# A change to a kernel

A Trainium2 kernel in Tile for eight cores. Each change is traced through the code before it is run; then its result is given, and at the end why.

## The inputs

From the reference program:

~~~python
D_MODEL = 2048
BATCH = 1
SEQ = 128
DEPTH = 1
DEC_BATCH = 1
DEC_SEQ = 512
PAST_LEN = 256
GRID_W = 64
HEAD_DIM = 128
ATTN_WIDTH = D_MODEL // 2
NA_HEADS = ATTN_WIDTH // HEAD_DIM
POOL_WIDTH = D_MODEL - ATTN_WIDTH
POOL_GROUPS = 4
POOL_GROUP_WIDTH = POOL_WIDTH // POOL_GROUPS
POOL_WINDOWS = (2, 4, 8, 16)
MIX_WIDTH = ATTN_WIDTH + POOL_WIDTH
IN_WIDTH = 3 * ATTN_WIDTH + POOL_WIDTH
WIN_R_MAX = 8
WIN_C = 16
STRIP_C = 2 * WIN_C
Q_BLOCK = 128
D_FF = ((8 * D_MODEL + 3 * 256 - 1) // (3 * 256)) * 256
EPS = 1e-6
NEG = -1e30
kernel_name = "hybrid_natten_poolmix_flow_step"
_drawn_inputs = setup_float32
def setup_float32(seed: int = 0) -> dict:
    key = jax.random.key(0)
    ks = jax.random.split(key, 24)
    f32 = jnp.float32
    def nrm(k, shape, scale):
        return jax.random.normal(k, shape, f32) * scale
    def gain(k, shape):
        return 1.0 + 0.05 * jax.random.normal(k, shape, f32)
    return {
        "x_prompt": nrm(ks[0], (BATCH, SEQ, D_MODEL), 1.0),
        "x_sample": nrm(ks[1], (DEC_BATCH, DEC_SEQ, D_MODEL), 1.0),
        "cache_k": nrm(ks[2], (DEC_BATCH, DEPTH, PAST_LEN, NA_HEADS, HEAD_DIM), 1.0),
        "cache_v": nrm(ks[3], (DEC_BATCH, DEPTH, PAST_LEN, NA_HEADS, HEAD_DIM), 1.0),
        "c": nrm(ks[4], (DEC_BATCH, D_MODEL), 1.0),
        "c_ctx": nrm(ks[5], (D_MODEL,), 1.0),
        "w_ada": nrm(ks[6], (DEPTH, D_MODEL, 6 * D_MODEL), 0.5 * D_MODEL ** -0.5),
        "b_ada": nrm(ks[7], (DEPTH, 6 * D_MODEL), 0.02),
        "norm1_g": gain(ks[8], (DEPTH, D_MODEL)),
        "w_in": nrm(ks[9], (DEPTH, D_MODEL, IN_WIDTH), D_MODEL ** -0.5),
        "q_norm_g": gain(ks[10], (DEPTH, HEAD_DIM)),
        "k_norm_g": gain(ks[11], (DEPTH, HEAD_DIM)),
        "rpb": nrm(ks[12], (DEPTH, NA_HEADS, 2 * WIN_R_MAX - 1, 2 * WIN_C - 1), 0.1),
        "w_pool": nrm(ks[13], (DEPTH, POOL_GROUPS, POOL_GROUP_WIDTH, POOL_GROUP_WIDTH), POOL_GROUP_WIDTH ** -0.5),
        "pool_scale": gain(ks[14], (DEPTH, POOL_WIDTH)),
        "out_norm_attn_g": gain(ks[15], (DEPTH, ATTN_WIDTH)),
        "out_norm_pool_g": gain(ks[16], (DEPTH, POOL_WIDTH)),
        "w_out": nrm(ks[17], (DEPTH, MIX_WIDTH, D_MODEL), MIX_WIDTH ** -0.5),
        "norm2_g": gain(ks[18], (DEPTH, D_MODEL)),
        "w_gate": nrm(ks[19], (DEPTH, D_MODEL, D_FF), D_MODEL ** -0.5),
        "w_up": nrm(ks[20], (DEPTH, D_MODEL, D_FF), D_MODEL ** -0.5),
        "w_down": nrm(ks[21], (DEPTH, D_FF, D_MODEL), D_FF ** -0.5),
    }
def setup_float32(seed=0):
    import zlib
    import numpy as np
    out = dict(_drawn_inputs(seed))
    spreads = {}
    factors = {'q_norm_g': 7.568,
     'rpb': 7.637,
     'pool_scale': 5.6,
     'out_norm_attn_g': 5.533,
     'out_norm_pool_g': 5.673,
     'norm2_g': 4.224}
    for name, (base, spread) in spreads.items():
        noise = np.random.default_rng([zlib.crc32(name.encode()), seed]).standard_normal(out[name].shape)
        drawn = base * np.exp(spread * noise) if base else spread * noise
        out[name] = __import__('jax').numpy.asarray(drawn.astype(out[name].dtype))
    for name, factor in factors.items():
        out[name] = (out[name] * factor).astype(out[name].dtype)
    return out
def setup_inputs():
    return {k: jnp.asarray(v).astype(jnp.bfloat16) for k, v in setup_float32(0).items()}
~~~

## The kernel

This version passes the check below. Lines that stand in the diff are not repeated here, as marked.

~~~python
import numpy as np
import ml_dtypes
import concourse.bass as bass
import concourse.tile as tile
from concourse import mybir
BF = mybir.dt.bfloat16
F32 = mybir.dt.float32
AF = mybir.ActivationFunctionType
OP = mybir.AluOpType
AX = mybir.AxisListType
GROUPS = [list(range(8))]
# ... lines 12 to 17 stand in the diff
    return {
        "cache_k": (None, None, None, EIGHT, None),
        "cache_v": (None, None, None, EIGHT, None),
        "rpb": (None, EIGHT, None, None),
        "w_pool": (None, ("core_a", "core_b"), None, "hbm"),
        "pool_scale": (None, EIGHT),
        "out_norm_attn_g": (None, EIGHT),
        "out_norm_pool_g": (None, EIGHT),
        "w_out": (None, None, EIGHT),
        "norm2_g": (None, EIGHT),
        "w_gate": (None, None, EIGHT),
        "w_up": (None, None, EIGHT),
        "w_down": (None, None, EIGHT),
    }
def _bf(a):
    return np.ascontiguousarray(a).astype(ml_dtypes.bfloat16)
def _raw_pos():
    cb, r, c = np.meshgrid(np.arange(4), np.arange(8), np.arange(16), indexing="ij")
    return (r * 64 + cb * 16 + c).reshape(-1)
def _band(length, w):
    t = np.arange(length)
    lo = np.clip(t - w // 2, 0, length)
    hi = np.clip(t + w // 2, 0, length)
    m = np.zeros((length, length), np.float64)
    for i in range(length):
        m[lo[i]:hi[i], i] = 1.0 / (hi[i] - lo[i])
    return m - np.eye(length)
def _band_table():
    raw = _raw_pos()
    rows = []
    for core in range(8):
        w = (2, 4, 8, 16)[core // 2]
        s = _band(512, w)[np.ix_(raw, raw)].reshape(4, 128, 512)
        p = _band(128, w)
        rows.append(np.concatenate([s[0], s[1], s[2], s[3], p], axis=1))
    return _bf(np.stack(rows))
def _mask_tables():
    onehot = np.zeros((16, 128), np.float32)
    for q in range(128):
        onehot[q % 16, q] = 1.0
    mask = []
    for qb in range(4):
        for kt in KEYT[qb]:
            qc = qb * 16 + np.arange(16)[:, None]
            kc = kt * 16 + np.arange(16)[None, :]
            qs = np.clip(qc - 8, 0, 48)
            mask.append(np.where((kc >= qs) & (kc < qs + 16), 0.0, -1e30))
    return _bf(np.concatenate([onehot] + mask, axis=1))
# ... lines 66 to 80 stand in the diff
        tc.psum_pool(name="psum", bufs=1) as pp,
    ):
        def at(off, shape, dt, name, bufs=1):
            return ar.tile(shape, dt, name=name, tag=name, offset=off, bufs=bufs)
        def small(shape, dt, name, bufs=1):
# ... lines 86 to 104 stand in the diff
        V.memset(onesf[:], 1.0)
        ones1 = small([128, 1], BF, "ones1")
        V.memset(ones1[:], 1.0)
# ... lines 108 to 114 stand in the diff
                SP.dma_start(
                    t[:, h * step:(h + 1) * step, :],
                    wada[:, h * step:(h + 1) * step, bass.ds(pid * 256 + j * 2048, 256)],
                )
# ... lines 119 to 190 stand in the diff
        V.tensor_scalar(ce[:], ce[:], 1.0, None, OP.add)
        V.reciprocal(ce[:], ce[:])
        sc = small([128, 16, 2], BF, "sc")
        V.tensor_tensor(
            sc[:].rearrange("p k c -> p c k"),
            ce[:].rearrange("p (c k) -> p c k", c=2),
# ... lines 197 to 214 stand in the diff
                V.tensor_scalar(adaS[:, j, t, :], ps[:, 0:2], vb[:, 2 * j + t:2 * j + t + 1], None, OP.add)
# ... lines 216 to 287 stand in the diff
        V.tensor_copy(ckT[:], tpc[:, 0:256])
        pay_a = [small([128, 390], BF, "pay_a0"), small([128, 260], BF, "pay_a1")]
        moff = {}
        o = 128
        for qb in range(4):
            moff[qb] = o
            o += 16 * len(KEYT[qb])
        def attention(t):
            ps = ps_big()
            if t == 4:
                nloc, n = 128, 128
                PE.matmul(ps[:, 0:128], lhsT=qT[:, 4, :], rhs=kT[:, 4, :], start=True, stop=True)
            else:
                kts = KEYT[t]
                nk = len(kts)
                nloc = nk * 128
                n = nloc + 256
                PE.matmul(ps[:, 0:nloc], lhsT=qT[:, t, :],
                          rhs=kT[:, kts[0]:kts[0] + nk, :], start=True, stop=False)
                b0 = 16 + (kts[0] - t) * 16
# ... lines 308 to 314 stand in the diff
                    PE.matmul(ps[:, nloc:nloc + 256], lhsT=qT[:, t, :], rhs=ckT[:], start=True, stop=True)
                else:
                    for i in range(2):
                        PE.matmul(ps[:, nloc + i * 128:nloc + (i + 1) * 128], lhsT=qT[:, t, :],
# ... lines 319 to 325 stand in the diff
            tp = ps_tp()
# ... lines 327 to 335 stand in the diff
                else:
                    vv = cv[:, i - nloc // 128, :]
                PE.matmul(po[:, 0:128], lhsT=vv, rhs=pT[:, i * 128:(i + 1) * 128], start=i == 0, stop=i == nt - 1)
            ch = 0 if t in CHUNKS[0] else 1
            i = CHUNKS[ch].index(t)
            pay = pay_a[ch]
# ... lines 342 to 372 stand in the diff
                PE.matmul(ps[:, 0:512], lhsT=ut[:, t, c * 128:(c + 1) * 128],
                          rhs=band[:, t * 512:(t + 1) * 512], start=t == 0, stop=t == 3)
            PE.matmul(ps[:, 512:640], lhsT=ut[:, 4, c * 128:(c + 1) * 128], rhs=band[:, 2048:2176],
                      start=True, stop=True)
            V.tensor_copy(dT[:, c, :], ps[:, 0:640])
        ps = ps_big()
# ... lines 379 to 400 stand in the diff
                    PE.matmul(ps[:, t * 128:(t + 1) * 128], lhsT=onesf[:], rhs=dg[:], start=True, stop=True)
                S.activation(rowg[:, gi, c, :], ps[:, 0:256], AF.Copy)
        s2 = small([128, 2, 2], F32, "s2")
        for t in range(2):
            V.tensor_scalar(s2[:, t, :], adaS[:, 4, t, :], 1.0, vb[:, 12 + t:13 + t], OP.add, OP.mult)
        wg = at(0, [128, 16, 704], BF, "wg")
# ... lines 407 to 426 stand in the diff
        rP = small([128, 5], F32, "rP")
        V.tensor_reduce(rP[:], evp[:, :, 640:650].bitcast(F32).rearrange("p r t -> p t r"), AX.X, OP.add)
        S.activation(rP[:], rP[:], AF.Ln, scale=1.0 / 1024, bias=eps[:, 0:1])
        S.activation(rP[:], rP[:], AF.Exp, scale=-0.5)
        for ch, toks in enumerate(CHUNKS):
            nt = len(toks)
            W = widths[ch]
            rA = small([128, 3], F32, "rA", bufs=2)
            V.tensor_reduce(
                rA[:, 0:nt], eva[ch][:, :, nt * 128:nt * 130].bitcast(F32).rearrange("p r t -> p t r"),
                AX.X, OP.add)
            S.activation(rA[:, 0:nt], rA[:, 0:nt], AF.Ln, scale=1.0 / 1024, bias=eps[:, 0:1])
            S.activation(rA[:, 0:nt], rA[:, 0:nt], AF.Exp, scale=-0.5)
# ... lines 440 to 446 stand in the diff
                for r in range(8):
                    PE.matmul(pa[:, 256:512], lhsT=evp[:, r, t * 128:(t + 1) * 128], rhs=w_out[:, 8 + r, :],
                              start=r == 0, stop=r == 7)
                ta = small([128, 256], F32, "ta", bufs=2)
                S.activation(ta[:], pa[:, 0:256], AF.Copy, scale=rA[:, i:i + 1])
                V.scalar_tensor_tensor(ta[:], pa[:, 256:512], rP[:, t:t + 1], ta[:], OP.mult, OP.add)
                V.tensor_tensor(ta[:], ta[:], rowg[:, 0, cnd, :], OP.mult)
                V.tensor_tensor(x1[:, t, :], ta[:], xs[:, t, :], OP.add)
                x1b = small([128, 256], BF, "x1b", bufs=2)
                S.activation(x1b[:], x1[:, t, :], AF.Copy)
                junk2 = small([128, 256], BF, "junk2", bufs=2)
                S.activation(junk2[:], x1[:, t, :], AF.Square, accum_out=ss2[:, i:i + 1])
                tp = ps_tp()
                for dt_ in range(2):
                    PE.transpose(tp[:, dt_ * 128:(dt_ + 1) * 128], x1b[:, dt_ * 128:(dt_ + 1) * 128], ident)
                for dt_ in range(2):
                    V.tensor_scalar(pay3[ch][:, dt_ * W + i * 128:dt_ * W + (i + 1) * 128],
# ... lines 464 to 476 stand in the diff
            n = nt * 128
            G.memset(aw[ch][64:128, 5, :], 0.0)
            r2 = small([128, 3], F32, "r2", bufs=2)
            V.tensor_reduce(
                r2[:, 0:nt], ev3[ch][:, :, 2 * W:2 * W + 2 * nt].bitcast(F32).rearrange("p r t -> p t r"),
# ... lines 482 to 493 stand in the diff
                    ps = ps_big()
                    m = 64 if ft == 5 else 128
                    if ft == 5:
                        for k in range(16):
                            PE.matmul(ps[:, 0:W], lhsT=wh[:, k, :],
                                      rhs=ev3[ch][:, k // 2, (k % 2) * W:(k % 2) * W + W],
                                      start=k == 0, stop=k == 15)
                        gp, up = ps[0:64, 0:512], ps[64:128, 0:512]
                        rbu = rb[64:128, :]
                    else:
                        for (wt, o2) in ((wg, 0), (wu, 512)):
                            for k in range(16):
                                PE.matmul(ps[:, o2:o2 + W], lhsT=wt[:, k, ft * 128:(ft + 1) * 128],
                                          rhs=ev3[ch][:, k // 2, (k % 2) * W:(k % 2) * W + W],
                                          start=k == 0, stop=k == 15)
                        gp, up = ps[:, 0:512], ps[:, 512:1024]
                        rbu = rb
# ... lines 511 to 547 stand in the diff
                        m = 64 if ft == 5 else 128
                        for r in range(8):
                            PE.matmul(pd[:, 0:256], lhsT=arv[ch][grp][0:m, r, slot, i * 128:(i + 1) * 128],
                                      rhs=wd[0:m, r, ft, :], start=j == 0, stop=j == 47)
                            j += 1
                ty = small([128, 256], F32, "ta", bufs=2)
# ... lines 554 to 560 stand in the diff
                else:
                    SP.dma_start(ys_view[:, t * 16:(t + 1) * 16, :], fin[:].rearrange("p r f -> p (r f)"))
~~~

## The check

Each version is built for the chip and then run in the instruction-level simulator with its race detector on. The run must end, and the outputs must be finite and agree with the reference within bounds. A version can fail by a data race, a semaphore race, a deadlock, NaN or inf, wrong values, a read of memory that it has not written, or a refusal by the build. The simulator fills memory that was never written with NaN and refuses most reads of bytes that still belong to an earlier tile. Tile gives a tile its slot at its first write; tiles of one tag take their slots in the order in which the code first writes them, while other ready work may be reordered; a deadlock over slots is found when the kernel is built.

## Change 1, to the kernel above

~~~diff
--- before.py
+++ after.py
@@ -12,6 +12,11 @@
 EIGHT = ("core_a", "core_b", "hbm")
 K = 1024
 EPS = 1e-6
+P2 = 48 * K
+PH = 69 * K
+P3 = 90 * K
+P4 = 122 * K
+P5 = 147 * K
 KEYT = {0: [0, 1], 1: [0, 1, 2], 2: [1, 2, 3], 3: [2, 3]}
 CHUNKS = ([4, 0, 1], [2, 3])
 def input_shard_spec():
@@ -66,15 +71,16 @@
 def kernel(tc: tile.TileContext, ins: dict, outs: list) -> None:
     nc = tc.nc
     V, S, G, PE, SP = nc.vector, nc.scalar, nc.gpsimd, nc.tensor, nc.sync
-    consts = nc.inline_tensor(
-        _bf(np.concatenate([np.eye(128), np.eye(128)[::-1]], axis=1)), name="c_ident"
-    )
-    identf_c = nc.inline_tensor(np.eye(128, dtype=np.float32), name="c_identf")
-    mask_c = nc.inline_tensor(_mask_tables(), name="c_mask")
+    cc_np = np.zeros((128, 800), np.float32)
+    cc_np[:, 0:128] = np.eye(128)
+    cc_np[:, 128:256] = np.eye(128)[::-1]
+    cc_np[0:16, 256:544] = _mask_tables().astype(np.float32)
+    consts_np = _bf(cc_np)
+    consts_np[:, 544:800] = np.ascontiguousarray(np.eye(128, dtype=np.float32)).view(ml_dtypes.bfloat16)
+    consts = nc.inline_tensor(consts_np, name="c_all")
     band_c = nc.inline_tensor(_band_table(), name="c_band")
     zero_c = nc.inline_tensor(_bf(np.zeros((1, 512))), name="c_zero")
     rpb_pad = nc.dram_tensor("rpb_pad", [1, 512], BF)
-    pid = nc.partition_id()
     with (
         tc.sbuf_pool(name="arena", bufs=1) as ar,
         tc.sbuf_pool(name="keep", bufs=1) as kp,
@@ -86,19 +92,34 @@
             return kp.tile(shape, dt, name=name, tag=name, bufs=bufs)
         def ps_big():
             return pp.tile([128, 1024], F32, name="ps_s", tag="s", bufs=2)
-        def ps_mm(shape=(128, 512), dt=F32):
-            return pp.tile(list(shape), dt, name="ps_mm", tag="mm", bufs=2)
+        def ps_po():
+            return pp.tile([128, 512], F32, name="ps_po", tag="po", bufs=1)
+        def ps_fill():
+            return pp.tile([128, 512], F32, name="ps_fill", tag="fill", bufs=1)
         def ps_tp(shape=(128, 1024), dt=BF):
             return pp.tile(list(shape), dt, name="ps_tp", tag="tp", bufs=2)
+        def gather(dst, src, stream):
+            dst, src = dst.bitcast(F32), src.bitcast(F32)
+            with tc.collective(replica_groups=GROUPS, shared_outs=[dst], sems=1, stream=stream) as cc:
+                inc = cc.remote_dma_broadcast_einops(
+                    dst, src, remote_sem=cc.sems[0], repeat="R p f -> S p R f")
+                cc.wait_inc(cc.sems[0], inc, acquire=[dst])
+                return cc.last_trigger
         S.preload_act_table_set("natural_log_exp_and_others")
         vecA = small([48, 128], BF, "vecA")
         SP.dma_start(vecA[0:16, :], ins["c"][:].rearrange("o (k p) -> (o k) p", p=128))
         SP.dma_start(vecA[16:32, :], ins["c_ctx"][:].rearrange("(k p) -> k p", p=128))
-        SP.dma_start(vecA[32:48, :], ins["norm1_g"][:].rearrange("o (k p) -> (o k) p", p=128))
-        cid = small([128, 256], BF, "cid")
-        S.dma_start(cid[:], consts[:])
-        ident = cid[:, 0:128]
-        jrev = cid[:, 128:256]
+        cst = small([128, 800], BF, "cst")
+        G.dma_start(cst[:], consts[:])
+        ident = cst[:, 0:128]
+        jrev = cst[:, 128:256]
+        mk = cst[0:16, 256:544]
+        identf = cst[:, 544:800].bitcast(F32)
+        G.dma_start(vecA[32:48, :], ins["norm1_g"][:].rearrange("o (k p) -> (o k) p", p=128))
+        pid = nc.partition_id()
+        x80 = at(P4, [80, 2048], BF, "x80")
+        SP.dma_start(x80[0:64, :], ins["x_sample"][0][bass.ds(pid * 64, 64), :])
+        SP.dma_start(x80[64:80, :], ins["x_prompt"][0][bass.ds(pid * 16, 16), :])
         eps = small([128, 1], F32, "eps")
         V.memset(eps[:], EPS)
         onesf = small([128, 128], F32, "onesf")
@@ -108,7 +129,7 @@
         wada = ins["w_ada"][:].rearrange("o (k p) n -> (o p) k n", p=128)
         ada = {}
         def load_ada(j, parts=2):
-            t = at(64 * K, [128, 16, 256], BF, "ada", bufs=4)
+            t = at(P3, [128, 16, 256], BF, "ada", bufs=4)
             ada[j] = t
             step = 16 // parts
             for h in range(parts):
@@ -119,72 +140,29 @@
         load_ada(1)
         load_ada(0)
         vecB = small([19, 128], BF, "vecB")
-        S.dma_start(
+        G.dma_start(
             vecB[0:12, :],
             ins["b_ada"][:].rearrange("o (j r t p) -> (o j) r t p", j=6, r=8, t=2)[:, bass.ds(pid, 1), :, :],
         )
-        S.dma_start(vecB[12:14, :], ins["norm2_g"][:].rearrange("o (t p) -> (o t) p", p=128))
+        G.dma_start(vecB[12:14, :], ins["norm2_g"][:].rearrange("o (t p) -> (o t) p", p=128))
         for i, n in enumerate(["out_norm_attn_g", "pool_scale", "out_norm_pool_g", "q_norm_g", "k_norm_g"]):
-            S.dma_start(vecB[14 + i:15 + i, :], ins[n][:])
-        xs_view = ins["x_sample"][0].rearrange("(r c) d -> r c d", c=64)
-        x_tiles = {}
-        order = [4, 0, 1, 2, 3]
-        def load_x(t):
-            xt = at(0, [128, 2048], BF, "x", bufs=3)
-            x_tiles[t] = xt
-            if t == 4:
-                SP.dma_start(xt[:], ins["x_prompt"][0])
-            else:
-                SP.dma_start(xt[:], xs_view[:, t * 16:(t + 1) * 16, :])
-        for t in order[:2]:
-            load_x(t)
-        win = ins["w_in"][:].rearrange("o (k p) (j n) -> (o p) k j n", p=128, j=4)
+            G.dma_start(vecB[14 + i:15 + i, :], ins[n][:])
         winu = ins["w_in"][:].rearrange("o (k p) n -> (o p) k n", p=128)
-        w_qkv = at(20 * K, [128, 16, 384], BF, "w_qkv")
-        w_u = at(32 * K, [128, 16, 256], BF, "w_u")
-        for h in range(4):
+        w_qkv = at(P2, [128, 16, 384], BF, "w_qkv")
+        w_u = at(P2 + 12 * K, [128, 16, 256], BF, "w_u")
+        def load_qkv(h):
+            out = []
             for j in range(3):
-                SP.dma_start(
+                out.append(SP.dma_start(
                     w_qkv[:, 4 * h:4 * h + 4, j * 128:(j + 1) * 128],
                     winu[:, 4 * h:4 * h + 4, bass.ds(pid * 128 + j * 1024, 128)],
-                )
-        for t in order[2:]:
-            load_x(t)
-        for h in range(2):
-            SP.dma_start(
-                w_u[:, 8 * h:8 * h + 8, :],
-                winu[:, 8 * h:8 * h + 8, bass.ds((pid // 2) * 256 + 3072, 256)],
-            )
-        mk = at(159008, [16, 288], BF, "mk")
-        S.dma_start(mk[:], mask_c[:])
-        chunk = at(158464, [128, 265], BF, "chunk")
-        rp = rpb_pad[:]
-        S.dma_start(rp, zero_c[:])
-        S.dma_start(rp[:, 16:16 + 465], ins["rpb"][:].rearrange("o h a b -> (o h) (a b)"))
-        S.dma_start(chunk[:], bass.AP(rp.tensor, 0, [[31, 8], [1, 16], [1, 265]]))
-        kgb = small([128, 128], BF, "kgb")
-        kg_ap = ins["k_norm_g"][:]
-        S.dma_start(kgb[:], bass.AP(kg_ap.tensor, 0, [[0, 128], [1, 128]]))
-        ck = at(156928, [128, 2, 128], BF, "ck")
-        S.dma_start(ck[:], ins["cache_k"][:].rearrange("a b (t p) h d -> (a b p) t (h d)", p=128))
-        cv = at(157440, [128, 2, 128], BF, "cv")
-        S.dma_start(cv[:], ins["cache_v"][:].rearrange("a b (t p) h d -> (a b p) t (h d)", p=128))
-        identf = small([128, 128], F32, "identf")
-        S.dma_start(identf[:], identf_c[:])
-        load_ada(2)
-        load_ada(4)
-        band = at(130 * K, [128, 2176], BF, "band")
-        SP.dma_start(band[:], band_c[:][bass.ds(pid, 1), :, :].rearrange("o p f -> (o p) f"))
-        wp = small([128, 2, 128], BF, "wp")
-        SP.dma_start(wp[:], ins["w_pool"][:].rearrange("a b (t p) e -> (a b p) t e", p=128))
-        load_ada(3)
-        w_out = at(122 * K, [128, 16, 256], BF, "w_out")
-        SP.dma_start(w_out[:], ins["w_out"][:].rearrange("o (k p) n -> (o p) k n", p=128))
-        load_ada(5)
+                ))
+            return out
+        load_qkv(0)
         ptA = ps_tp((128, 48))
-        PE.transpose(ptA[:], vecA[:], cid[0:48, 0:48])
+        PE.transpose(ptA[:, 0:32], vecA[0:32, :], cst[0:32, 0:32])
         cT = small([128, 48], F32, "cT")
-        V.tensor_copy(cT[:], ptA[:])
+        V.tensor_copy(cT[:, 0:32], ptA[:, 0:32])
         ce = small([128, 32], F32, "ce")
         V.tensor_scalar(ce[:], cT[:, 0:32], -80.0, None, OP.max)
         S.activation(ce[:], ce[:], AF.Exp, scale=-1.0)
@@ -197,18 +175,42 @@
             cT[:, 0:32].rearrange("p (c k) -> p c k", c=2),
             OP.mult,
         )
-        ptB = ps_tp((128, 20))
-        PE.transpose(ptB[:, 0:19], vecB[:], cid[0:19, 0:19])
+        xn = at(P4 + 4 * K, [80, 2048], BF, "xn")
+        r1 = small([80, 1], F32, "r1")
+        S.activation(xn[:], x80[:], AF.Square, accum_out=r1[:])
+        S.activation(r1[:], r1[:], AF.Ln, scale=1.0 / 2048, bias=eps[0:80, 0:1])
+        S.activation(r1[:], r1[:], AF.Exp, scale=-0.5)
+        V.tensor_scalar(xn[:], x80[:], r1[:, 0:1], None, OP.mult)
+        payA = at(P4 + 8 * K, [128, 16, 48], BF, "payA")
+        payB = at(P4 + 10 * K, [128, 16, 32], BF, "payB")
+        for half in range(2):
+            tp = ps_tp()
+            for kk in range(8):
+                k = half * 8 + kk
+                PE.transpose(tp[:, kk * 80:(kk + 1) * 80], xn[:, k * 128:(k + 1) * 128], cst[0:80, 0:80])
+            tv = tp[:, 0:640].rearrange("p (k f) -> p k f", f=80)
+            ks = slice(half * 8, half * 8 + 8)
+            V.tensor_copy(payA[:, ks, 0:32], tv[:, :, 0:32])
+            S.activation(payA[:, ks, 32:48], tv[:, :, 64:80], AF.Copy)
+            V.tensor_copy(payB[:, ks, :], tv[:, :, 32:64])
+        hA = at(P4 + 11 * K, [128, 8, 768], BF, "hA")
+        hB = at(P4, [128, 8, 512], BF, "hB")
+        hM = at(PH, [128, 16, 640], BF, "hM")
+        trig = gather(hA[:], payA[:].rearrange("p k f -> p (k f)"), "xA")
+        ptB = ps_tp((128, 36))
+        PE.transpose(ptB[:, 0:19], vecB[:], cst[0:19, 0:19])
+        PE.transpose(ptB[:, 20:36], vecA[32:48, :], cst[32:48, 32:48])
         vb = small([128, 19], F32, "vb")
         V.tensor_copy(vb[:], ptB[:, 0:19])
+        V.tensor_copy(cT[:, 32:48], ptB[:, 20:36])
         qs = small([128, 1], F32, "qs")
-        V.tensor_scalar(qs[:], vb[:, 17:18], 128.0 ** -0.5, None, OP.mult)
+        V.scalar_tensor_tensor(qs[:], vb[:, 17:18], 128.0 ** -0.5, vb[:, 18:19], OP.mult, OP.mult)
         psop = small([128, 1], F32, "psop")
         V.tensor_tensor(psop[:], vb[:, 15:16], vb[:, 16:17], OP.mult)
         adaS = small([128, 6, 2, 2], F32, "adaS")
         def ada_mm(j):
             for t in range(2):
-                ps = ps_mm()
+                ps = ps_fill()
                 for k in range(16):
                     PE.matmul(ps[:, 0:2], lhsT=ada[j][:, k, t * 128:(t + 1) * 128],
                               rhs=sc[:, k, :], start=k == 0, stop=k == 15)
@@ -216,72 +218,104 @@
         ada_mm(1)
         ada_mm(0)
         ev1 = small([128, 8, 8], F32, "ev1")
-        with tc.collective(replica_groups=GROUPS, shared_outs=[ev1[:]], sems=1, stream="e1") as cc:
-            inc = cc.remote_dma_broadcast_einops(
-                ev1[:], adaS[:, 0:2, :, :].rearrange("p j t c -> p (j t c)"),
-                remote_sem=cc.sems[0], repeat="R p f -> S p R f")
-            cc.wait_inc(cc.sems[0], inc, acquire=[ev1[:]])
+        gather(ev1[:], adaS[:, 0:2, :, :].rearrange("p j t c -> p (j t c)"), "e1")
+        gather(hB[:], payB[:].rearrange("p k f -> p (k f)"), "xB")
         s1 = small([128, 2, 16], F32, "s1")
         for c in range(2):
             V.scalar_tensor_tensor(
                 s1[:, c, :].rearrange("p (r t) -> p r t", t=2),
                 ev1[:, :, 4 + c:8:2], 1.0,
                 cT[:, 32:48].rearrange("p (r t) -> p r t", t=2), OP.add, OP.mult)
+        for h in range(1, 4):
+            for ld in load_qkv(h):
+                tc.add_manual_dep(ld.ins, trig.ins.name, mybir.DependencyInfo(
+                    mybir.DependencyClass.NoSync, mybir.DependencyReason.DATA), reason="queue order")
+        for h in range(2):
+            SP.dma_start(
+                w_u[:, 8 * h:8 * h + 8, :],
+                winu[:, 8 * h:8 * h + 8, bass.ds((pid // 2) * 256 + 3072, 256)],
+            )
+        chunk = at(P5 + 27 * K, [128, 265], BF, "chunk")
+        rp = rpb_pad[:]
+        G.dma_start(rp, zero_c[:])
+        G.dma_start(rp[:, 16:16 + 465], ins["rpb"][:].rearrange("o h a b -> (o h) (a b)"))
+        G.dma_start(chunk[:], bass.AP(rp.tensor, 0, [[31, 8], [1, 16], [1, 265]]))
+        kgb = small([128, 128], BF, "kgb")
+        kg_ap = ins["k_norm_g"][:]
+        G.dma_start(kgb[:], bass.AP(kg_ap.tensor, 0, [[0, 128], [1, 128]]))
+        ck = at(P5 + 28 * K, [128, 2, 128], BF, "ck")
+        SP.dma_start(ck[:], ins["cache_k"][:].rearrange("a b (t p) h d -> (a b p) t (h d)", p=128))
+        cv = at(P5 + 28 * K + 512, [128, 2, 128], BF, "cv")
+        SP.dma_start(cv[:], ins["cache_v"][:].rearrange("a b (t p) h d -> (a b p) t (h d)", p=128))
+        load_ada(2)
+        load_ada(4)
+        band = at(P5 + 8 * K, [128, 2176], BF, "band")
+        SP.dma_start(band[:], band_c[:][bass.ds(pid, 1), :, :].rearrange("o p f -> (o p) f"))
+        wp = small([128, 2, 128], BF, "wp")
+        SP.dma_start(wp[:], ins["w_pool"][:].rearrange("a b (t p) e -> (a b p) t e", p=128))
+        w_out = at(P5, [128, 16, 256], BF, "w_out")
+        SP.dma_start(w_out[:], ins["w_out"][:].rearrange("o (k p) n -> (o p) k n", p=128))
+        load_ada(3)
         xs = small([128, 5, 256], BF, "xs")
-        hT = {}
-        ss1 = small([128, 5], F32, "ss1")
-        for t in order:
-            xt = x_tiles[t]
-            xn = at(12 * K, [128, 2048], BF, "xn", bufs=2)
-            S.activation(xn[:], xt[:], AF.Square, accum_out=ss1[:, t:t + 1])
-            r1 = small([128, 1], F32, "r1", bufs=2)
-            S.activation(r1[:], ss1[:, t:t + 1], AF.Ln, scale=1.0 / 2048, bias=eps[:, 0:1])
-            S.activation(r1[:], r1[:], AF.Exp, scale=-0.5)
-            V.tensor_scalar(xn[:], xt[:], r1[:, 0:1], None, OP.mult)
-            G.tensor_copy(xs[:, t, :], xt[:, bass.ds(pid * 256, 256)])
-            h = at(40 * K, [128, 16, 128], BF, "hT", bufs=5)
-            hT[t] = h
-            cnd = 1 if t == 4 else 0
-            for half in range(2):
-                tp = ps_tp()
-                for kk in range(8):
-                    k = half * 8 + kk
-                    PE.transpose(tp[:, kk * 128:(kk + 1) * 128], xn[:, k * 128:(k + 1) * 128], ident)
-                for kk in range(8):
-                    k = half * 8 + kk
-                    scl = s1[:, cnd, k:k + 1]
-                    sft = ev1[:, k // 2, (k % 2) * 2 + cnd:(k % 2) * 2 + cnd + 1]
-                    if kk % 8 in (0, 2, 3, 5, 6):
-                        V.tensor_scalar(h[:, k, :], tp[:, kk * 128:(kk + 1) * 128], scl, sft, OP.mult, OP.add)
-                    else:
-                        S.activation(h[:, k, :], tp[:, kk * 128:(kk + 1) * 128], AF.Identity, scale=scl, bias=sft)
-        qT = at(152064, [128, 5, 128], BF, "qT")
-        kT = at(153344, [128, 5, 128], BF, "kT")
-        vt = at(154624, [128, 5, 128], BF, "vt")
+        xs_view = ins["x_sample"][0].rearrange("(r c) d -> r c d", c=64)
+        for t in (4, 0, 1, 2, 3):
+            if t == 4:
+                SP.dma_start(xs[:, t, :], ins["x_prompt"][0][:, bass.ds(pid * 256, 256)])
+            else:
+                SP.dma_start(xs[:, t, :], xs_view[:, t * 16:(t + 1) * 16, bass.ds(pid * 256, 256)])
+        hA4 = hA[:].rearrange("p r (k f) -> p r k f", f=48)
+        hB4 = hB[:].rearrange("p r (k f) -> p r k f", f=32)
+        def modulate(dst, src, k, cnd, eng):
+            scl = s1[:, cnd, k:k + 1]
+            sft = ev1[:, k // 2, (k % 2) * 2 + cnd:(k % 2) * 2 + cnd + 1]
+            if eng is V:
+                V.tensor_scalar(dst, src, scl, sft, OP.mult, OP.add)
+            else:
+                S.activation(dst, src, AF.Identity, scale=scl, bias=sft)
+        def modulate_pair(src4, k, t0, eng):
+            modulate(hM[:, k, t0 * 128:t0 * 128 + 256].rearrange("p (b r c) -> p b r c", b=2, c=16),
+                     src4[:, :, k, 0:32].rearrange("p r (b c) -> p b r c", b=2), k, 0, eng)
+        def hview(t, k):
+            return hM[:, k, t * 128:(t + 1) * 128]
+        qT = at(P5 + 20 * K, [128, 5, 128], BF, "qT")
+        kT = at(P5 + 20 * K + 1280, [128, 5, 128], BF, "kT")
+        vt = at(P5 + 20 * K + 2560, [128, 5, 128], BF, "vt")
         pay_p = small([128, 906], BF, "pay_p")
-        for t in order:
-            ps = ps_big()
-            for k in range(16):
-                PE.matmul(ps[:, 0:384], lhsT=hT[t][:, k, :], rhs=w_qkv[:, k, :], start=k == 0, stop=k == 15)
+        def qkv_post(t, ps):
             junk = small([128, 128], BF, "junk", bufs=2)
             st = small([128, 2], F32, "st", bufs=2)
             S.activation(junk[:], ps[:, 0:128], AF.Square, accum_out=st[:, 0:1])
             S.activation(junk[:], ps[:, 128:256], AF.Square, accum_out=st[:, 1:2])
             S.activation(st[:], st[:], AF.Ln, scale=1.0 / 128, bias=eps[:, 0:1])
             S.activation(st[:], st[:], AF.Exp, scale=-0.5)
-            qk = at(155904, [128, 256], BF, "qk", bufs=2)
+            qk = at(P5 + 24 * K, [128, 256], BF, "qk", bufs=2)
             V.tensor_scalar(qk[:, 0:128], ps[:, 0:128], st[:, 0:1], None, OP.mult)
             V.tensor_scalar(qk[:, 128:256], ps[:, 128:256], st[:, 1:2], None, OP.mult)
-            V.tensor_copy(vt[:, t, :], ps[:, 256:384])
+            S.activation(vt[:, t, :], ps[:, 256:384], AF.Copy)
             tp = ps_tp()
             PE.transpose(tp[:, 0:128], qk[:, 0:128], ident)
             PE.transpose(tp[:, 128:256], qk[:, 128:256], ident)
-            V.tensor_scalar(qT[:, t, :], tp[:, 0:128], qs[:, 0:1], None, OP.mult)
-            V.tensor_scalar(kT[:, t, :], tp[:, 128:256], vb[:, 18:19], None, OP.mult)
+            V.tensor_copy(qT[:, t, :], tp[:, 0:128])
+            V.tensor_scalar(kT[:, t, :], tp[:, 128:256], qs[:, 0:1], None, OP.mult)
             if t == 4:
-                V.tensor_tensor(pay_p[:, 650:778], qk[:, 128:256], kgb[:], OP.mult)
+                G.tensor_tensor(pay_p[:, 650:778], qk[:, 128:256], kgb[:], OP.mult)
                 G.tensor_copy(pay_p[:, 778:906], vt[:, 4, :])
-        ckT = at(157952, [128, 256], BF, "ckT")
+        pq = {4: ps_big(), 0: ps_big(), 1: ps_fill()}
+        for k in range(16):
+            modulate(hM[:, k, 512:640].rearrange("p (r c) -> p r c", c=16), hA4[:, :, k, 32:48], k, 1, S)
+            modulate_pair(hA4, k, 0, V)
+            for t in (4, 0, 1):
+                PE.matmul(pq[t][:, 0:384], lhsT=hview(t, k), rhs=w_qkv[:, k, :], start=k == 0, stop=k == 15)
+        for t in (4, 0, 1):
+            qkv_post(t, pq[t])
+        pq = {2: ps_big(), 3: ps_big()}
+        for k in range(16):
+            modulate_pair(hB4, k, 2, V if k % 5 < 3 else S)
+            for t in (2, 3):
+                PE.matmul(pq[t][:, 0:384], lhsT=hview(t, k), rhs=w_qkv[:, k, :], start=k == 0, stop=k == 15)
+        for t in (2, 3):
+            qkv_post(t, pq[t])
+        ckT = at(P5 + 29 * K, [128, 256], BF, "ckT")
         tpc = ps_tp()
         for i in range(2):
             PE.transpose(tpc[:, i * 128:(i + 1) * 128], ck[:, i, :], ident)
@@ -308,7 +342,7 @@
                 c3 = chunk[:]
                 bias_ap = bass.AP(c3.tensor, c3.offset + b0, [list(c3.ap[0]), [16, nk], [31, 8], [1, 16]])
                 PE.matmul(ps[:, 0:nloc], lhsT=jrev, rhs=bias_ap, start=False, stop=False)
-                m3 = mk[:]
+                m3 = mk
                 mask_ap = bass.AP(m3.tensor, m3.offset + moff[t], [list(m3.ap[0]), [16, nk], [0, 8], [1, 16]])
                 PE.matmul(ps[:, 0:nloc], lhsT=mk[:, 0:128], rhs=mask_ap, start=False, stop=True)
                 if nk == 2:
@@ -319,7 +353,7 @@
                                   rhs=ckT[:, i * 128:(i + 1) * 128], start=True, stop=True)
             nm = small([128, 2], F32, "nm", bufs=2)
             V.tensor_reduce(nm[:, 0:1], ps[:, 0:n], AX.X, OP.max, negate=True)
-            p = at(146944, [128, 640], BF, "p", bufs=2)
+            p = at(P5 + 15 * K, [128, 640], BF, "p", bufs=2)
             S.activation(p[:, 0:n], ps[:, 0:n], AF.Exp, bias=nm[:, 0:1], accum_out=nm[:, 1:2])
             V.reciprocal(nm[:, 1:2], nm[:, 1:2])
             V.tensor_scalar(p[:, 0:n], p[:, 0:n], nm[:, 1:2], None, OP.mult)
@@ -327,9 +361,9 @@
             nt = n // 128
             for i in range(nt):
                 PE.transpose(tp[:, i * 128:(i + 1) * 128], p[:, i * 128:(i + 1) * 128], ident)
-            pT = at(149504, [128, 640], BF, "pT", bufs=2)
+            pT = at(P5 + 17 * K + 512, [128, 640], BF, "pT", bufs=2)
             V.tensor_copy(pT[:, 0:n], tp[:, 0:n])
-            po = ps_mm()
+            po = ps_po()
             for i in range(nt):
                 if i * 128 < nloc:
                     vv = vt[:, 4 if t == 4 else KEYT[t][i], :]
@@ -342,31 +376,25 @@
             S.activation(pay[:, i * 128:(i + 1) * 128], po[:, 0:128], AF.Copy, scale=vb[:, 14:15])
             sq = small([128, 128], BF, "sq", bufs=2)
             S.activation(sq[:], po[:, 0:128], AF.Square)
-            pst = ps_mm()
+            pst = po[:, 256:512]
             PE.matmul(pst[:, 0:1], lhsT=sq[:], rhs=ones1[:], start=True, stop=True)
             so = len(CHUNKS[ch]) * 128 + 2 * i
             V.tensor_copy(pay[:, so:so + 2].bitcast(F32), pst[:, 0:1])
-        def gather(dst, src, stream):
-            dst, src = dst.bitcast(F32), src.bitcast(F32)
-            with tc.collective(replica_groups=GROUPS, shared_outs=[dst], sems=1, stream=stream) as cc:
-                inc = cc.remote_dma_broadcast_einops(
-                    dst, src, remote_sem=cc.sems[0], repeat="R p f -> S p R f")
-                cc.wait_inc(cc.sems[0], inc, acquire=[dst])
-        eva = [at(96 * K, [128, 8, 390], BF, "eva0"), at(103 * K, [128, 8, 260], BF, "eva1")]
-        evp = at(107 * K + 512, [128, 8, 906], BF, "evp")
+        eva = [at(P4 + 14 * K + 512, [128, 8, 390], BF, "eva0"), at(P4 + 20 * K + 768, [128, 8, 260], BF, "eva1")]
+        evp = at(P4, [128, 8, 906], BF, "evp")
         for t in CHUNKS[0]:
             attention(t)
         gather(eva[0][:], pay_a[0][:], "e2a")
         for t in CHUNKS[1]:
             attention(t)
         gather(eva[1][:], pay_a[1][:], "e2b")
-        ut = at(136 * K, [128, 5, 256], BF, "ut")
-        for t in order:
-            ps = ps_mm()
+        ut = at(P5 + 12 * K + 512, [128, 5, 256], BF, "ut")
+        for t in (4, 0, 1, 2, 3):
+            ps = ps_fill()
             for k in range(16):
-                PE.matmul(ps[:, 0:256], lhsT=hT[t][:, k, :], rhs=w_u[:, k, :], start=k == 0, stop=k == 15)
+                PE.matmul(ps[:, 0:256], lhsT=hview(t, k), rhs=w_u[:, k, :], start=k == 0, stop=k == 15)
             S.activation(ut[:, t, :], ps[:, 0:256], AF.Copy)
-        dT = at(139 * K, [128, 2, 640], BF, "dT")
+        dT = at(PH, [128, 2, 640], BF, "dT")
         for c in range(2):
             ps = ps_big()
             for t in range(4):
@@ -379,22 +407,24 @@
         for (a, b) in ((0, 512), (512, 640)):
             for c in range(2):
                 PE.matmul(ps[:, a:b], lhsT=wp[:, c, :], rhs=dT[:, c, a:b], start=c == 0, stop=c == 1)
-        sqp = at(142 * K, [128, 640], BF, "sqp")
+        sqp = at(P5 + 25 * K, [128, 640], BF, "sqp")
         S.activation(sqp[:], ps[:, 0:640], AF.Square, scale=vb[:, 15:16])
         V.tensor_scalar(pay_p[:, 0:640], ps[:, 0:640], psop[:, 0:1], None, OP.mult)
-        pst = ps_mm()
+        pst = ps_fill()
         for t in range(5):
             PE.matmul(pst[:, t:t + 1], lhsT=sqp[:, t * 128:(t + 1) * 128], rhs=ones1[:], start=True, stop=True)
         V.tensor_copy(pay_p[:, 640:650].bitcast(F32), pst[:, 0:5])
         gather(evp[:], pay_p[:], "e2p")
         SP.dma_start(outs[2][0, 0].rearrange("t h d -> t (h d)"), evp[:, :, 650:778])
         SP.dma_start(outs[3][0, 0].rearrange("t h d -> t (h d)"), evp[:, :, 778:906])
-        for j in (2, 4, 3, 5):
+        for j in (2, 4, 3):
             ada_mm(j)
-        rowg = at(61440, [128, 2, 2, 256], F32, "rowg")
+        load_ada(5)
+        ada_mm(5)
+        rowg = small([128, 2, 2, 256], F32, "rowg")
         for gi, j in enumerate((2, 5)):
             for c in range(2):
-                ps = ps_mm()
+                ps = ps_fill()
                 for t in range(2):
                     dg = small([128, 128], F32, "dg", bufs=2)
                     V.tensor_scalar(dg[:], identf[:], adaS[:, j, t, c:c + 1], None, OP.mult)
@@ -407,20 +437,20 @@
         wu = at(22 * K, [128, 16, 704], BF, "wu")
         gsrc = ins["w_gate"][:].rearrange("o (k p) n -> (o p) k n", p=128)
         usrc = ins["w_up"][:].rearrange("o (k p) n -> (o p) k n", p=128)
-        for (a, b) in ((0, 256), (256, 704)):
+        for (a, b) in ((0, 256), (256, 512), (512, 704)):
             SP.dma_start(wg[:, :, a:b], gsrc[:, :, a:b])
             SP.dma_start(wu[:, :, a:b], usrc[:, :, a:b])
         wh = at(44 * K, [128, 16, 128], BF, "wh")
         G.tensor_copy(wh[:, :, 0:64], wg[:, :, 640:704])
         G.tensor_copy(wh[:, :, 64:128], wu[:, :, 640:704])
-        wd = at(64 * K, [128, 8, 6, 256], BF, "wd")
+        wd = at(P3, [128, 8, 6, 256], BF, "wd")
         dsrc = ins["w_down"][:].rearrange("o (r f) n -> (o r) f n", r=8)
         for r in range(8):
             SP.dma_start(wd[:, r, 0:5, :], dsrc[r, 0:640, :].rearrange("(t p) n -> p t n", p=128))
         SP.dma_start(wd[0:64, :, 5, :], dsrc[:, 640:704, :].rearrange("r p n -> p r n"))
         x1 = small([128, 5, 256], F32, "x1")
         pay3 = [small([128, 778], BF, "pay3a"), small([128, 516], BF, "pay3b")]
-        ev3 = [at(156 * K, [128, 8, 778], BF, "ev3a"), at(168 * K + 512, [128, 8, 516], BF, "ev3b")]
+        ev3 = [at(P2, [128, 8, 778], BF, "ev3a"), at(P2 + 12 * K + 512, [128, 8, 516], BF, "ev3b")]
         widths = (386, 256)
         for t in range(2):
             V.tensor_copy(pay3[0][:, t * 386 + 384:t * 386 + 386], adaS[:, 3, t, :])
@@ -440,7 +470,7 @@
             ss2 = small([128, 3], F32, "ss2", bufs=2)
             for i, t in enumerate(toks):
                 cnd = 1 if t == 4 else 0
-                pa = ps_mm()
+                pa = ps_big()
                 for r in range(8):
                     PE.matmul(pa[:, 0:256], lhsT=eva[ch][:, r, i * 128:(i + 1) * 128], rhs=w_out[:, r, :],
                               start=r == 0, stop=r == 7)
@@ -464,13 +494,13 @@
                                     tp[:, dt_ * 128:(dt_ + 1) * 128], s2[:, dt_, cnd:cnd + 1], None, OP.mult)
             V.tensor_copy(pay3[ch][:, 2 * W:2 * W + 2 * nt].bitcast(F32), ss2[:, 0:nt])
             gather(ev3[ch][:], pay3[ch][:], "e3%d" % ch)
-        aw = [at(48 * K, [128, 6, 384], BF, "awA"), at(53 * K, [128, 6, 256], BF, "awB")]
+        aw = [at(P5 + 19 * K, [128, 6, 384], BF, "awA"), at(P5 + 24 * K, [128, 6, 256], BF, "awB")]
         arv = [
-            [at(96 * K, [128, 8, 3, 384], BF, "arA0"), at(114 * K, [128, 8, 3, 384], BF, "arA1")],
-            [at(132 * K, [128, 8, 3, 256], BF, "arB0"), at(144 * K, [128, 8, 3, 256], BF, "arB1")],
+            [at(PH, [128, 8, 3, 384], BF, "arA0"), at(P5, [128, 8, 3, 384], BF, "arA1")],
+            [at(P4, [128, 8, 3, 256], BF, "arB0"), at(P4 + 12 * K + 256, [128, 8, 3, 256], BF, "arB1")],
         ]
         bgu = small([128, 6, 2, 2], F32, "bgu")
-        FT = ([5, 0, 1], [2, 3, 4])
+        FT = ([0, 1, 2], [3, 4, 5])
         for ch, toks in enumerate(CHUNKS):
             nt = len(toks)
             W = widths[ch]
@@ -482,12 +512,12 @@
                 AX.X, OP.add)
             S.activation(r2[:, 0:nt], r2[:, 0:nt], AF.Ln, scale=1.0 / 2048, bias=eps[:, 0:1])
             S.activation(r2[:, 0:nt], r2[:, 0:nt], AF.Exp, scale=-0.5)
-            pr = ps_mm()
+            pr = ps_po()
             for i in range(nt):
                 dg = small([128, 128], F32, "dg", bufs=2)
                 V.tensor_scalar(dg[:], identf[:], r2[:, i:i + 1], None, OP.mult)
                 PE.matmul(pr[:, i * 128:(i + 1) * 128], lhsT=onesf[:], rhs=dg[:], start=True, stop=True)
-            rb = at(57344, [128, 384], F32, "rb", bufs=2)
+            rb = at(P5 + 27 * K, [128, 384], F32, "rb", bufs=2)
             S.activation(rb[:, 0:n], pr[:, 0:n], AF.Copy)
             for grp in range(2):
                 for slot, ft in enumerate(FT[grp]):
@@ -511,37 +541,25 @@
                     if ch == 0:
                         V.tensor_copy(bgu[0:m, ft, 0, :], gp[:, 384:386])
                         V.tensor_copy(bgu[0:m, ft, 1, :], up[:, 384:386])
-                    g1 = at(90112, [128, 384], F32, "g1", bufs=2)
-                    u1 = at(93184, [128, 384], F32, "u1", bufs=2)
-                    sg = at(96256, [128, 384], BF, "sg", bufs=2)
+                    g1 = at(P3 + 24 * K, [128, 384], F32, "g1", bufs=2)
+                    u1 = at(P3 + 27 * K, [128, 384], F32, "u1", bufs=2)
+                    sg = at(P3 + 30 * K, [128, 384], BF, "sg", bufs=2)
                     V.tensor_tensor(g1[0:m, 0:n], gp[:, 0:n], rb[0:m, 0:n], OP.mult)
                     V.tensor_tensor(u1[0:m, 0:n], up[:, 0:n], rbu[:, 0:n], OP.mult)
                     spans = ((0, 128, 1), (128, 384, 0)) if ch == 0 else ((0, 256, 0),)
                     for (a, b, cnd) in spans:
                         S.activation(sg[0:m, a:b], g1[0:m, a:b], AF.Silu, bias=bgu[0:m, ft, 0, cnd:cnd + 1])
                         V.scalar_tensor_tensor(
-                            aw[ch][0:m, grp * 3 + slot, a:b] if False else aw[ch][0:m, ft, a:b],
+                            aw[ch][0:m, ft, a:b],
                             u1[0:m, a:b], bgu[0:m, ft, 1, cnd:cnd + 1], sg[0:m, a:b], OP.add, OP.mult)
                 dst = arv[ch][grp]
-                if grp == 0:
-                    pieces = ((0, 5), (1, 0))
-                    with tc.collective(replica_groups=GROUPS, shared_outs=[dst[:]], sems=1,
-                                       stream="e4%d%d" % (ch, grp)) as cc:
-                        inc = cc.remote_dma_broadcast_einops(
-                            dst[:, :, 0, :], aw[ch][:, 5, :], remote_sem=cc.sems[0], repeat="R p f -> S p R f")
-                        inc += cc.remote_dma_broadcast_einops(
-                            dst[:, :, 1:3, :].rearrange("p r t f -> p r (t f)"),
-                            aw[ch][:, 0:2, :].rearrange("p t f -> p (t f)"),
-                            remote_sem=cc.sems[0], repeat="R p f -> S p R f")
-                        cc.wait_inc(cc.sems[0], inc, acquire=[dst[:]])
-                else:
-                    gather(dst[:].rearrange("p r t f -> p r (t f)"),
-                           aw[ch][:, 2:5, :].rearrange("p t f -> p (t f)"), "e4%d%d" % (ch, grp))
+                gather(dst[:].rearrange("p r t f -> p r (t f)"),
+                       aw[ch][:, 3 * grp:3 * grp + 3, :].rearrange("p t f -> p (t f)"), "e4%d%d" % (ch, grp))
         ys_view = outs[1][0].rearrange("(r c) d -> r c d", c=64)
         for ch, toks in enumerate(CHUNKS):
             for i, t in enumerate(toks):
                 cnd = 1 if t == 4 else 0
-                pd = ps_mm()
+                pd = ps_po() if i % 2 == 0 else ps_fill()
                 j = 0
                 for grp in range(2):
                     for slot, ft in enumerate(FT[grp]):
@@ -554,7 +572,7 @@
                 V.tensor_tensor(ty[:], pd[:, 0:256], rowg[:, 1, cnd, :], OP.mult)
                 fo = small([128, 256], BF, "fo", bufs=2)
                 V.tensor_tensor(fo[:], ty[:], x1[:, t, :], OP.add)
-                fin = at(156 * K + (ch * 3 + i) * 4 * K, [128, 8, 256], BF, "fin%d" % t)
+                fin = at((ch * 3 + i) * 4 * K, [128, 8, 256], BF, "fin%d" % t)
                 gather(fin[:], fo[:], "e5%d" % t)
                 if t == 4:
                     SP.dma_start(outs[0][0], fin[:].rearrange("p r f -> p (r f)"))
~~~

### Trace

**Step 1. Hunks in order.**
- Header: offsets P2=48K, PH=69K, P3=90K, P4=122K, P5=147K.
- Constants: identity, reversal, mask and fp32 identity become one `c_all`, loaded into `cst` [128,800].
- PSUM tags: `mm` is replaced by `po` and `fill` (1 buffer each); `gather` moves up and returns `cc.last_trigger`.
- Loads: each core reads 80 token rows into `x80`; small loads go to G; `w_qkv` loads are split.
- Input: `x80` is normalised, transposed, packed into `payA`/`payB`, and gathered into `hA`/`hB`.
- `ptB` takes a second transpose; `qs` gets a second factor.
- `hT` becomes `hM`, filled by `modulate`; `qkv_post` holds the per-tile work; `qT` and `kT` scaling change; `ckT` moves.
- Attention: `mk` is a view, `p`/`pT` move, `pst` is `po[:, 256:512]`.
- Gathers, `ut`, `dT`, `rowg`, `ev3`, `aw`, `arv`, `rb`, `fin` move; `FT` is reordered; the grp 0 special collective is dropped.

**Step 2. Constants.** `cc_np[0:16, 256:544]` has 288 columns. The mask table is 128 + 16·(2+3+3+2) = 288, so it fits. `identf = cst[:, 544:800].bitcast(F32)` is 256 bf16 = 128 fp32 starting at byte 1088, a multiple of 4. `mk` is now an AP; `m3 = mk` carries its own offset, and `m3.offset + moff[t]` adds to it. Consistent.

**Step 3. PSUM space.** `s`: 2×4 KiB = 4 banks; `po` 1; `fill` 1; `tp` 2×2 KiB = 2. The total is 8 banks.

**Step 4. Arena overlaps.** `w_qkv` 48K–60K, `w_u` 60K–68K, `hM` 69K–89K, `ada` 90K–122K. `x80` P4+0–4K, `xn` 4–8K, `payA` 8–9.5K, `payB` 10–11K, `hA` 11–23K; `hB` P4+0–8K follows `x80` and `xn`, whose last reader is the transpose loop. `evp` is 14496 bytes, ending before 14.5K. `eva0` ends at 21088 and `eva1` starts at 21248, ending at 25408, below 25600. `ev3a` is 12448 bytes, below 12.5K; `ev3b` ends below 21K. `arA0` ends at 87K; `arA1` ends at P5+18K, below `awA` at 19K–23.5K; `awB` is 24–27K and `rb` 27–30K. `fin` reaches 20K over `wg`, whose readers all come earlier. No pair is live together in the written order.

**Step 5. Total space.** The arena ends at 177K = 181248 bytes. The printed `keep` tiles, rounded to 32 bytes, come to about 29.7 kB, `rowg` 4096, `x1` 5120 and `xs` 2560 being large. The sum is about 210980. The Trainium skill (SBUF page) gives about 208 KiB usable, 212992. It fits by about 2 KB, with no printed consumer left over.

**Step 6. Token layout.** Core R sends grid row R. `payA[:, k, 0:32]` holds columns 0–31, `32:48` its 16 prompt rows; `payB` holds columns 32–63. In `modulate_pair`, `"p r (b c) -> p b r c"` into `hM[:, k, t0*128:...]` places token (r, c) of block b at b·128 + r·16 + c. That matches `x_sample` viewed as `(r c)` with 16-column blocks. For t0=2 the source is `hB4`, columns 32–63. The prompt goes to 512 + r·16 + c. Correct at k=0, 8 and 15.

**Step 7. Interleaved accumulation.** At k=0 tiles 4, 0 and 1 each start in a separate bank (`s` slot 0, `s` slot 1, `fill`), and all stop at k=15. One group's start clears bits only in its own bank. `fill` was last held by `ada_mm(0)`, whose reads end before `s1`. Tiles 2 and 3 take `s` slots after `qkv_post(4)` and `qkv_post(0)`. No cycle of slots appears.

**Step 8. `ptB`.** `PE.transpose(ptB[:, 0:19], vecB...)` reads rows from partition 0, and `PE.transpose(ptB[:, 20:36], vecA[32:48, :], cst[32:48, 32:48])` from partition 32. The odd count zeroes column 19; the second starts at 20, so no value is lost. Are these two row tiles writing one bank? By row starts 0 and 32, they are, and the Trainium skill (PSUM page) warns that different row tiles may not access one bank at the same time. Whether the check's detector models row tiles is not shown by the printed lines. This stays open as a possible bank conflict.

**Step 9. `pst` in `po`.** `pst[:, 0:1]` is column 256 of the bank holding `po[:, 0:128]`. Its start clears bits, not data; the `po` group has stopped, and the matmul needs `sq`, which reads `po`. Closed by `S.activation(sq[:], po[:, 0:128], AF.Square)`.

**Step 10. Query and key gains.** Before: `qT` was multiplied by `qs` = q_gain·128^-0.5, `kT` by `vb[:, 18:19]` (k_gain). Now `qs` = q_gain·128^-0.5·k_gain, `V.tensor_copy(qT[:, t, :], tp[:, 0:128])` and `V.tensor_scalar(kT..., qs[:, 0:1])`. For local scores `qT·kT` the product over each head dimension is unchanged. Partition of the transposed tiles is the head dimension, so the fold is exact apart from rounding.

**Step 11. The other reader of `qT`.** `PE.matmul(ps[:, nloc:nloc + 256], lhsT=qT[:, t, :], rhs=ckT[:], ...)` and its two-piece form also read `qT`. `ckT` has to carry q_gain·128^-0.5 now. Its writer is `V.tensor_copy(ckT[:], tpc[:, 0:256])`, printed and in no hunk; the hunk changes only the `ckT` address. The source `ck` is loaded by DMA from `cache_k` with no scaling. Nothing supplies the factor.

**Step 12. Size of the error.** `q_norm_g` is about 7.568, and 7.568·0.0884 ≈ 0.669. A normalised query has length about 11.3, and cached keys are unit normals. Cached logits should have a spread near 7.6 and now have about 11.3, while local logits keep 7.6. Over 256 cached keys the largest logit moves from about 21 to about 31, so cached keys swamp the local ones and many queries change winner. This holds for t=0..3 on all eight heads. `AF.Exp` uses the row maximum as bias, so all stays finite. The output norm rescales but does not undo a changed mixture, and `w_out` carries it into the sample output `outs[1]`. The prompt block t=4 has no cache term and is right.

**Step 13. Remaining places.** `FT` [0,1,2],[3,4,5] matches `aw[ch][:, 3*grp:3*grp+3, :]`, and `wd[0:m, r, ft, :]` follows `ft`. `aw[64:128, 5]` is zeroed by `G.memset` before its gather. `load_ada(5)` takes a slot freed by an earlier `ada_mm`. `G.tensor_tensor` on `qk` and `kgb` has SBUF operands only. `cT[:, 32:48]` is written from `ptB` before `s1`. The edge on `trig` points from the loads to an earlier trigger, so it makes no cycle.

**Step 14. Weighing.** The missing query gain on the cached-key scores is certain on every schedule and gives finite wrong sample outputs. The row-tile pair in `ptB` is possible only, depending on what the detector models, and the space margin is thin but positive. The forecast is wrong values in the sample output, from `qT` being unscaled against a plain `ckT`.

Verdict before the run: it gives wrong values (chance of passing: 4 in 100).

### Result

The version failed with a data race.

~~~text
concourse.bass_interp.WorkerRaceCondition: Worker process crashed during simulation: 1 (exit code 1), 2 (exit code 1), 3 (exit code 1), 4 (exit code 1), 5 (exit code 1), 6 (exit code 1), 7 (exit code 1), 8 (exit code 1)
Worker 1 raised bass_rust.PsumBankConflict: PSUM bank conflict (core 0): PE WRITE(ps_tp_196) and the earlier PE WRITE(ps_tp_196) both use PSUM bank 1, partitions 0-31, and nothing orders them: the earlier instruction is PE instruction #68 and engine PE is only synchronized with PE instructions through #46. PSUM collision: two Tensor Engine matmuls from different row tiles (stationary operands at SBUF partitions 0 and 32, tiling mode 32x128) write the same PSUM bank quadrant (partitions 0-127 and 0-127) without ordering. The PE array runs different row tiles of one tiling mode concurrently; on  [cut]
Prior Instruction I-197 :  PE Matmult wait:S[DVE_88]>=11 out=[dt.bfloat16@ps_tp_196_set:[[36, 128], [1, 19]]] in=[dt.bfloat16@cst_107_set:[[800, 19], [1, 19]], dt.bfloat16@vecB_132_set:[[128, 19], [1, 128]]] start_tensor_calc=True stop_tensor_calc=True is_transpose=True tile_size=(32, 128) tile_position=(0, 0) ldweights=False  layer=timed_kernel
Current Instruction I-198 :  PE Matmult out=[dt.bfloat16@ps_tp_196_set+20:[[36, 128], [1, 16]]] in=[dt.bfloat16@cst_107_set+25632:[[800, 16], [1, 16]], dt.bfloat16@vecA_104_set+4096:[[128, 16], [1, 128]]] start_tensor_calc=True stop_tensor_calc=True is_transpose=True tile_size=(32, 128) tile_position=(32, 0) ldweights=False  update:S[PE_88]+=4 layer=timed_kernel
Prior Instruction Traceback:
File "kernel.py", line 201, in kernel
PE.transpose(ptB[:, 0:19], vecB[:], cst[0:19, 0:19])
~~~

## Trying a fix

Step 8 found this: I-197 (`vecB`, rows from 0) and I-198 (`vecA`, rows from 32) both write `ps_tp_196`, bank 1, unordered; the message is cut after that. The second transpose needs its own PSUM tile. Step 11's missing query gain on `ckT` is mended too.

~~~diff
--- before.py
+++ after.py
@@ -198,10 +198,11 @@
         hM = at(PH, [128, 16, 640], BF, "hM")
         trig = gather(hA[:], payA[:].rearrange("p k f -> p (k f)"), "xA")
-        ptB = ps_tp((128, 36))
+        ptB = ps_tp((128, 20))
         PE.transpose(ptB[:, 0:19], vecB[:], cst[0:19, 0:19])
-        PE.transpose(ptB[:, 20:36], vecA[32:48, :], cst[32:48, 32:48])
+        ptC = ps_tp((128, 16))
+        PE.transpose(ptC[:], vecA[32:48, :], cst[32:48, 32:48])
         vb = small([128, 19], F32, "vb")
         V.tensor_copy(vb[:], ptB[:, 0:19])
-        V.tensor_copy(cT[:, 32:48], ptB[:, 20:36])
+        V.tensor_copy(cT[:, 32:48], ptC[:])
         qs = small([128, 1], F32, "qs")
         V.scalar_tensor_tensor(qs[:], vb[:, 17:18], 128.0 ** -0.5, vb[:, 18:19], OP.mult, OP.mult)
@@ -320,5 +321,5 @@
         for i in range(2):
             PE.transpose(tpc[:, i * 128:(i + 1) * 128], ck[:, i, :], ident)
-        V.tensor_copy(ckT[:], tpc[:, 0:256])
+        V.tensor_scalar(ckT[:], tpc[:, 0:256], 128.0 ** -0.5, vb[:, 17:18], OP.mult, OP.mult)
         pay_a = [small([128, 390], BF, "pay_a0"), small([128, 260], BF, "pay_a1")]
         moff = {}
~~~

Two live PSUM tiles never share a bank, so the row tiles at 0 and 32 no longer meet. The `tp` tag has two slots; `ptB` and `ptC` fill both and need only earlier copies to finish, so no slot cycle or extra space arises. Cached scores regain q_gain·128^-0.5 through `ckT`, without the key gain. The remaining risk is an ordering fault in the moved arena buffers or gathers, which the early stop hid. Chance of passing: 77 in 100.

The patched version passed the check.

The patch cures the conflict: the run passes, though not run on a chip. "The second transpose needs its own PSUM tile" overstates: starting both operands at partition 0 would avoid row tile 32 too. It gives up packing both transposes into `ptB` and fills one more `tp` slot. The `ckT` hunk restores the query factor by the code's arithmetic; no run tested it alone. No other such pair is printed.

## Why change 1 failed

The Trainium skill's PSUM page gives the rule: different row tiles may not access one bank at the same time, and software must order them. Disjoint columns do not help. Before the change `vecA[:]` went through one transpose from partition 0 into `ptA`, and `ptB` held only the transpose of `vecB`.

The conflict can show on a chip too. The page measured TensorE writes from different row tiles on trn2: error 1004 at four or more fp32 columns per matmul, silently wrong sums at one or two. These bf16 transposes were not run on a chip.

The trace in hindsight. Step 8 found the pair and the rule, then stopped at "Whether the check's detector models row tiles is not shown by the printed lines". What remained was the order: the two calls are adjacent, neither reads the other's output, and nothing printed waits between them. Step 14 then called the pair "possible only" and put it behind a fault seen only at comparison. A bank conflict stops the run before outputs are compared.

Steps 10 to 12 hold as a second fault in the code: `V.tensor_copy(ckT[:], tpc[:, 0:256])` lacks the q gain and 128^-0.5. The patched version multiplies by both. The wrong values themselves were not run.

Step 4 does not list `sg`, but its conclusion stands there too: `sg` at P3+30K with two 768-byte buffers ends at 124416 bytes, below P4 at 124928.

To carry over. When a transpose or matmul with few rows is moved to operands starting at partition 32, 64 or 96, or put beside one that starts there, check whether another TensorE write from a different row tile goes to the same PSUM bank and quadrant with no wait between; disjoint columns do not separate them.
